# A change to a kernel

A Trainium2 kernel in raw Bass. Each change is traced through the code before it is run; then its result is given, and at the end why.

## The inputs

From the reference program:

~~~python
D_MODEL = 1024
BATCH = 1
SEQ = 512
DEPTH = 2
N_MEM = 256
N_MIXERS = 2
N_GLA = (DEPTH + 1) // 2
N_CONV = DEPTH // 2
GLA_HEADS = 4
GLA_DK = 128
GLA_DV = 256
GLA_QK = GLA_HEADS * GLA_DK
GLA_V = GLA_HEADS * GLA_DV
GLA_GATE_RANK = 16
GLA_GATE_NORM = 16.0
GLA_CHUNK = 64
CONV_CH = D_MODEL
CONV_WIDTH = 31
MEM_HEADS = 4
MEM_DH = 128
MEM_W = MEM_HEADS * MEM_DH
D_FF = 2816
ALPHA = (2 * DEPTH) ** 0.25
BETA = (8 * DEPTH) ** -0.25
LN_EPS = 1e-5
RMS_EPS = 1e-6
GLA_IN = 2 * GLA_QK + 2 * GLA_V + GLA_GATE_RANK + MEM_W
GLA_OUT_IN = GLA_V + MEM_W
CONV_IN = 2 * CONV_CH + MEM_W
CONV_OUT_IN = CONV_CH + MEM_W
kernel_name = "hybrid_gla_conformer_deepnorm_memory"
_drawn_inputs = setup_inputs
def setup_inputs(seed: int = 0) -> dict:
    key = jax.random.key(seed)
    ks = jax.random.split(key, 20)
    nrm = lambda k, shape, s: jax.random.normal(k, shape, jnp.float32) * s
    return {
        "x": nrm(ks[0], (BATCH, SEQ, D_MODEL), 1.0),
        "mem": nrm(ks[1], (BATCH, N_MEM, D_MODEL), 1.0),
        "ln_g": 1.0 + nrm(ks[2], (DEPTH, 3, D_MODEL), 0.01),
        "ln_b": nrm(ks[3], (DEPTH, 3, D_MODEL), 0.01),
        "ffn1_w_gu": nrm(ks[4], (DEPTH, D_MODEL, 2 * D_FF), D_MODEL ** -0.5),
        "ffn1_w_down": nrm(ks[5], (DEPTH, D_FF, D_MODEL), BETA * D_FF ** -0.5),
        "ffn2_w_gu": nrm(ks[6], (DEPTH, D_MODEL, 2 * D_FF), D_MODEL ** -0.5),
        "ffn2_w_down": nrm(ks[7], (DEPTH, D_FF, D_MODEL), BETA * D_FF ** -0.5),
        "mem_w_kv": nrm(ks[8], (DEPTH, D_MODEL, 2 * MEM_W), D_MODEL ** -0.5),
        "gla_w_in": nrm(ks[9], (N_GLA, D_MODEL, GLA_IN), D_MODEL ** -0.5),
        "gla_w_gate2": nrm(ks[10], (N_GLA, GLA_GATE_RANK, GLA_QK), GLA_GATE_RANK ** -0.5),
        "gla_b_gate": nrm(ks[11], (N_GLA, GLA_QK), 0.01),
        "gla_g_onorm": 1.0 + nrm(ks[12], (N_GLA, GLA_DV), 0.01),
        "gla_w_out": nrm(ks[13], (N_GLA, GLA_OUT_IN, D_MODEL), BETA * GLA_OUT_IN ** -0.5),
        "conv_w_in": nrm(ks[14], (N_CONV, D_MODEL, CONV_IN), D_MODEL ** -0.5),
        "conv_w_dw": nrm(ks[15], (N_CONV, CONV_WIDTH, CONV_CH), CONV_WIDTH ** -0.5),
        "conv_b_dw": nrm(ks[16], (N_CONV, CONV_CH), 0.01),
        "conv_ln_g": 1.0 + nrm(ks[17], (N_CONV, CONV_CH), 0.01),
        "conv_ln_b": nrm(ks[18], (N_CONV, CONV_CH), 0.01),
        "conv_w_out": nrm(ks[19], (N_CONV, CONV_OUT_IN, D_MODEL), BETA * CONV_OUT_IN ** -0.5),
    }
def setup_inputs(seed=0):
    import zlib
    import numpy as np
    out = dict(_drawn_inputs(seed))
    spreads = {}
    factors = {'gla_w_gate2': 3.108,
     'gla_b_gate': 24.252,
     'gla_g_onorm': 55.629,
     'conv_b_dw': 8.0,
     'conv_ln_g': 53.668,
     'conv_ln_b': 54.165,
     'mem': 3.328,
     'mem_w_kv': 3.24}
    for name, (base, spread) in spreads.items():
        noise = np.random.default_rng([zlib.crc32(name.encode()), seed]).standard_normal(out[name].shape)
        drawn = base * np.exp(spread * noise) if base else spread * noise
        out[name] = __import__('jax').numpy.asarray(drawn.astype(out[name].dtype))
    for name, factor in factors.items():
        out[name] = (out[name] * factor).astype(out[name].dtype)
    return out
~~~

## The kernel

This version passes the check below. Parts that the changes do not touch are left out, as marked.

~~~python
from contextlib import ExitStack
import concourse.bass as bass
from concourse import mybir
ALU = mybir.AluOpType
ACT = mybir.ActivationFunctionType
F32 = mybir.dt.float32
F32R = mybir.dt.float32r
I32 = mybir.dt.int32
AX_X = mybir.AxisListType.X
P = 128
SEQ = 512
D = 1024
DK = D // P
TB = SEQ // P
NMEM = 256
MB = NMEM // P
FF = 2816
FK = FF // P
HEADS = 4
# ... lines 20 to 25 left out
DEPTH = 2
ALPHA = (2 * DEPTH) ** 0.25
# ... lines 28 to 33 left out
ROW_G, ROW_B = 0, DEPTH * 3 * DK
# ... lines 35 to 37 left out
ROW_ONORM = ROW_GATE + HEADS
# ... lines 39 to 42 left out
GLA_N, GLA_OUT_N = 46, 62
CONV_N, CONV_OUT_N = 146, 160
# ... lines 45 to 47 left out
A_K, B_K = 4, 8
# ... lines 49 to 56 left out
def build(nc, a, out):
    kv_dram = nc.dram_tensor("kv_scratch", (DEPTH, P, 2048), F32, kind="Internal").ap()
    with ExitStack() as ctx:
# ... lines 60 to 73 left out
        whi = sb("whi", [P, 2, 8, 256], F32R)
# ... lines 75 to 87 left out
        ident = sb("ident", [P, P])
# ... lines 89 to 91 left out
        exp_last = sb("exp_last", [P, HEADS, NCH])
        xin, mem_in, mem_hi, mem_lo, kv_t, kv_v, rows_in, dw_in = views(
            ("xin", [P, TB, D], F32), ("mem_in", [P, MB, D], F32),
            ("mem_hi", [P, DK, NMEM], F32R), ("mem_lo", [P, DK, NMEM], F32R),
            ("kv_t", [P, DEPTH, 8, NMEM], F32), ("kv_v", [P, DEPTH, MB, 512], F32),
            ("rows_in", [ROWS, P], F32), ("dw_in", [WIDTH, D], F32))
        h_hi, h_lo = views(("h_hi", [P, FK, SEQ], F32R), ("h_lo", [P, FK, SEQ], F32R))
        qkv, mo_hi_g, mo_lo_g, qm_g, bk, ke, v_tok = views(
            ("qkv", [P, 16, SEQ], F32), ("mo_hi_g", [P, HEADS, SEQ], F32R), ("mo_lo_g", [P, HEADS, SEQ], F32R),
            ("qm_g", [P, HEADS, SEQ], F32), ("bk", [P, HEADS, SEQ], F32), ("ke", [P, HEADS, SEQ], F32),
            ("v_tok", [P, TB, D], F32))
        _, states, att0 = views(
            ("q_k", [P, 8, SEQ], F32), ("states", [P, 2, 7, 256], F32), ("att0", [P, TB, P], F32))
        _, r_act, _, y_lo, y_hi = views(
            ("q_k2", [P, 8, SEQ], F32), ("r_act", [P, 8, SEQ], F32), ("mo_qm", [P, 12, SEQ], F32),
            ("y_lo", [P, 8, SEQ], F32R), ("y_hi", [P, 8, SEQ], F32R))
        conv_in, qm_c, mo_hi_c, mo_lo_c, kv_c, pp_c, c_lo, cin_hi, cin_lo = views(
            ("conv_in", [P, DK, PAD + SEQ], F32), ("qm_c", [P, HEADS, SEQ], F32),
            ("mo_hi_c", [P, HEADS, SEQ], F32R), ("mo_lo_c", [P, HEADS, SEQ], F32R),
            ("kv_c", [P, 2048], F32), ("pp_c", [P, 2048], F32), ("c_lo", [P, DK, SEQ], F32R),
            ("cin_hi", [P, 2, PAD + SEQ], F32R), ("cin_lo", [P, 2, PAD + SEQ], F32R))
# ... lines 113 to 118 stand in the diff
        w_gate2 = act_out[0][0:RANK, :]
        uflat = u[:, :, :].rearrange("p k s -> p (k s)")
        kv_of = [uflat[:, 0:2048], kv_c[:, :]]
        pp_of = [uflat[:, 2048:4096], pp_c[:, :]]
        qm_of = [qm_g, qm_c]
        mo_hi_of, mo_lo_of = [mo_hi_g, mo_hi_c], [mo_lo_g, mo_lo_c]
        bank = [ctx.enter_context(nc.psum_tensor(f"bank{i}", [P, SEQ], F32)) for i in range(8)]
        rows_loaded, mem_loaded, x_loaded, consts, gate_w_loaded = (
            sem(n) for n in ("rows_loaded", "mem_loaded", "x_loaded", "consts", "gate_w_loaded"))
        raw_loaded = [sem("raw_loaded0"), sem("raw_loaded1")]
        hi_ready, lo_ready, w_used = sem("hi_ready"), sem("lo_ready"), sem("w_used")
        tr_done, tr_evac = sem("tr_done"), sem("tr_evac")
        mem_hi_ready, mem_ready = sem("mem_hi_ready"), sem("mem_ready")
        kv_evac, kvv_done, kvv_evac, kv_stored, kv_loaded = (
            sem(n) for n in ("kv_evac", "kvv_done", "kvv_evac", "kv_stored", "kv_loaded"))
# ... lines 134 to 140 left out
        centred, normed, affine_done, x_hi_ready, x_ready = (
            sem(n) for n in ("centred", "normed", "affine_done", "x_hi_ready", "x_ready"))
        gla_evac, z_mm, gate_act, gate_chain, vt_mm, v_evac, exps, prods = (
            sem(n) for n in ("gla_evac", "z_mm", "gate_act", "gate_chain", "vt_mm", "v_evac",
# ... lines 145 to 161 left out
        def _(sp):
            def load(n, s, src, free=None):
                if not isinstance(n, int) or n >= 2:
                    sp.wait_ge(lo_ready, n - 1 if free is None else free)
# ... lines 166 to 168 left out
            def ffn(f):
                layer, which = divmod(f, 2)
                w_gu = a["ffn1_w_gu" if which == 0 else "ffn2_w_gu"][layer].rearrange("(k p) n -> p k n", p=P)
                w_dn = a["ffn1_w_down" if which == 0 else "ffn2_w_down"][layer].rearrange("(k p) n -> p k n", p=P)
                n0 = FFN_N[f]
                with sp.Fori(0, FK // 2) as i:
                    load(n0 + 2 * i, 0, cols(w_gu, i * 256))
                    load(n0 + 2 * i + 1, 1, cols(w_gu, i * 256 + FF))
                n0 += FK
                with sp.Fori(0, 4) as p:
                    k = 0
                    for c, kc in enumerate(DOWN_K):
                        load(n0 + 4 * p + c, c % 2, cols(w_dn[:, k:k + kc, :], p * 256))
                        k += kc
            def out_proj(w, n0, free=None):
                w = w.rearrange("(k p) n -> p k n", p=P)
                wa, wb = w[:, B_K:B_K + A_K, :], w[:, 0:B_K, :]
# ... lines 186 to 193 left out
            def load_parameters():
                r0 = 0
                for name, rows in (("ln_g", DEPTH * 3 * DK), ("ln_b", DEPTH * 3 * DK), ("conv_b_dw", DK),
                                   ("conv_ln_g", DK), ("conv_ln_b", DK), ("gla_b_gate", HEADS), ("gla_g_onorm", 2)):
# ... lines 198 to 204 left out
            for layer in range(DEPTH):
                w = a["mem_w_kv"][layer].rearrange("(k p) n -> p k n", p=P)
                for c in range(4):
                    n = KV_N + 4 * layer + c
# ... lines 209 to 212 left out
            ffn(0)
            w = a["gla_w_in"][0].rearrange("(k p) n -> p k n", p=P)
            n = GLA_N
# ... lines 216 to 225 left out
            out_proj(a["gla_w_out"][0], GLA_OUT_N)
            ffn(1)
            ffn(2)
# ... lines 229 to 241 left out
            out_proj(a["conv_w_out"][0], CONV_OUT_N, free=DIAG_N)
            ffn(3)
# ... lines 244 to 250 left out
        def _(pool):
            def split_lo(n, s, kc=8, width=256, after_dve=False):
                pool.wait_ge(hi_ready, n + 1)
                if after_dve:
                    pool.wait_ge(lo_ready, n)
                nc.gpsimd.tensor_tensor(wlo[:, s, 0:kc, 0:width], raw[:, s, 0:kc, 0:width],
                                        whi[:, s, 0:kc, 0:width].bitcast(F32), ALU.subtract).then_inc(lo_ready, 1)
# ... lines 258 to 266 left out
            def rsqrt(ln):
                pool.wait_ge(var_ready, ln + 1)
                nc.gpsimd.tensor_tensor(rs, var, minus_half[:, 0:TB], ALU.pow).then_inc(rs_ready, 1)
            def ffn(f):
                n0 = FFN_N[f]
                split_lo(n0 + 2, 0, after_dve=True)
                split_lo(n0 + 3, 1)
                with pool.Fori(1, FK // 2 - 1) as i:
                    split_lo(n0 + 2 * i + 2, 0)
                    split_lo(n0 + 2 * i + 3, 1)
                down(n0 + FK)
            def down(n0):
                split_lo(n0, 0, 6)
                split_lo(n0 + 1, 1, 6)
                with pool.Fori(0, 3) as p:
                    for c in range(4):
                        split_lo(n0 + 4 * p + 2 + c, c % 2, DOWN_K[(c + 2) % 4])
                split_lo(n0 + 14, 0, 6)
                split_lo(n0 + 15, 1, 4)
            nc.gpsimd.memset(ones[:, :], 1.0).then_inc(consts, 1)
            nc.gpsimd.memset(ident[:, :], 0.0).then_inc(consts, 1)
            pool.wait_ge(consts, 2)
            nc.gpsimd.affine_select(out=ident[:, :], in_=ident[:, :], compare_op=ALU.not_equal, fill=1.0,
                                    base=0, pattern=[[-1, P]], channel_multiplier=1).then_inc(consts, 1)
            nc.gpsimd.memset(minus_half, -0.5).then_inc(consts, 1)
            for k in range(DK):
                pool.wait_ge(mem_hi_ready, 2 * k + 2)
                nc.gpsimd.tensor_tensor(mem_lo[:, k, :], kv_t[:, 0, k, :],
# ... lines 295 to 299 left out
            ffn(0)
            split_lo(GLA_N, 0, 8, P)
# ... lines 302 to 304 left out
            m = att_mask.rearrange("p (b i) -> p b i", b=TB)
            nc.gpsimd.affine_select(out=m, in_=m, compare_op=ALU.is_ge, fill=0.0, base=0,
                                    pattern=[[0, TB], [1, P]], channel_multiplier=-1).then_inc(gla_masks, 1)
            pool.wait_ge(gla_masks, 2)
            nc.gpsimd.memset(m[0:CHUNK, :, CHUNK:P], 0.0).then_inc(gla_masks, 1)
            split_lo(GLA_N + 2, 0, after_dve=True)
            split_lo(GLA_N + 3, 1, 8, P)
            with pool.Fori(0, 5) as i:
                split_lo(GLA_N + 4 + 2 * i, 0)
                split_lo(GLA_N + 5 + 2 * i, 1)
            split_lo(GLA_N + 14, 0)
            pool.wait_ge(rms_var, 1)
# ... lines 317 to 324 stand in the diff
            split_lo(FFN_N[2], 0)
            lo_of_x(LN_FFN[1], xlo, xhi)
            ffn(2)
            split_lo(CONV_N, 0)
            lo_of_x(LN_FFN[2], xlo, xhi)
            nc.gpsimd.memset(conv_in[:, :, 0:PAD], 0.0).then_inc(conv_pad, 1)
            def glu(i, c_evac):
                pool.wait_ge(conv_evac, c_evac)
                for t in range(2):
# ... lines 334 to 336 left out
            split_lo(n0 + 2, 0, after_dve=True)
            split_lo(n0 + 3, 1)
            glu(0, 4)
            split_lo(n0 + 4, 0)
            split_lo(n0 + 5, 1)
            glu(1, 8)
            split_lo(n0 + 6, 0)
            split_lo(n0 + 7, 1)
            split_lo(n0 + 8, 0)
            split_lo(n0 + 9, 1)
# ... lines 347 to 351 left out
            def diag_lo(g):
# ... lines 353 to 355 left out
                for t in range(2):
                    last = nc.gpsimd.tensor_tensor(
                        wlo[:, g % 2, 0:kc, t * P:(t + 1) * P],
                        ident[:, :].rearrange("p (a c) -> p a c", a=1).to_broadcast([P, kc, P]),
                        taps[:, :, t:t + 1].to_broadcast([P, kc, P]), ALU.mult)
                last.then_inc(lo_ready, 1)
            diag_lo(0)
            glu(2, 20)
            diag_lo(1)
            diag_lo(2)
            diag_lo(3)
            for c in range(3):
                split_lo(CONV_OUT_N + c, c % 2, (A_K, A_K, B_K)[c])
# ... lines 369 to 376 stand in the diff
            rsqrt(LN_FFN[3])
        @block.scalar
        def _(act):
            def split_hi(turn, s, kc=8, width=256, late=False):
                n = 2 * turn + s
                if isinstance(n, int) and n >= N_CHUNKS:
                    return
                if not isinstance(n, int) or n >= 2:
                    act.wait_ge(w_used, n - 1)
# ... lines 386 to 389 left out
                nc.scalar.copy(whi[:, s, 0:kc, 0:width], raw[:, s, 0:kc, 0:width]).then_inc(hi_ready, 1)
            def ffn_pair(f, i, nxt):
                t0 = FFN_N[f] // 2
                act.wait_ge(w_used, FFN_N[f] + 2 * i + 1)
                split_hi(t0 + i + 1, 0, 8 if nxt else DOWN_K[0], late=f == 3)
                for t in range(2):
                    if not isinstance(i, int) or f + i > 0:
                        act.wait_ge(h_done, FK * f + 2 * i)
                    nc.scalar.activation(act_out[t], bank[t][:, :], ACT.Silu).then_inc(silu_done, 1)
                act.wait_ge(w_used, FFN_N[f] + 2 * i + 2)
                split_hi(t0 + i + 1, 1, 8 if nxt else DOWN_K[1], late=f == 3)
                if isinstance(i, int) and f + i == 0:
                    act.wait_ge(kv_stored, 64)
                for t in range(2):
                    act.wait_ge(mul_done, FK * f + 2 * i + t + 1)
                    nc.scalar.copy(h_hi[:, bass.ds(2 * i + t, 1), :], act_out[t].rearrange("p (a s) -> p a s", a=1)).then_inc(h_hi_done, 1)
# ... lines 406 to 428 left out
            def out_proj(ln, n0):
                for q in range(2):
                    t0 = n0 // 2 + 2 * q
                    if q:
                        split_hi(t0 + 1, 0, B_K)
                    if ln == LN_GLA_OUT or q:
                        split_hi(t0 + 1, 1, B_K)
# ... lines 436 to 438 left out
                    split_hi(t0 + 2, 0, A_K if q == 0 else 8)
                    squares(ln, 2 * q + 1)
                    split_hi(t0 + 2, 1, A_K if q == 0 else 8)
# ... lines 442 to 464 left out
            def ffn(f):
                ffn_pair(f, 0, True)
                with act.Fori(1, FK // 2 - 1) as i:
                    ffn_pair(f, i, True)
                ffn_pair(f, FK // 2 - 1, False)
                down_pair(f, 0)
                with act.Fori(1, 3) as p:
                    down_pair(f, p)
                down_pair(f, 3, last=True)
                if f < 3:
                    norm(LN_FFN[f])
            def exps_of(m, h):
                g = HEADS * m + h
                probs = pp_of[m][:, 0:1024].rearrange("p (b m) -> p b m", b=TB)
# ... lines 479 to 481 left out
                for b in range(TB):
# ... lines 483 to 485 left out
            def probs_back(m, h):
                g = HEADS * m + h
                probs_t = pp_of[m][:, 1024:2048].rearrange("p (b s) -> p b s", b=MB)
# ... lines 489 to 492 left out
            def mo_hi_copy(m, h):
                g = HEADS * m + h
                act.wait_ge(mo_mm, g + 1)
                nc.scalar.copy(mo_hi_of[m][:, h, :], bank[7][:, :]).then_inc(mo_hi_done, 1)
            def x_part(k0):
                for k in range(k0, k0 + 4):
                    act.wait_ge(tr_done, 1 + DK + k)
                    nc.scalar.copy(u[:, k, :], bank[4 + k % 4][:, :]).then_inc(tr_evac, 1)
                    act.wait_ge(tr_evac, 1 + k)
                    nc.scalar.copy(xhi[:, k, :], u[:, k, :]).then_inc(x_hi_ready, 1)
            for k in range(DK):
                act.wait_ge(tr_done, 1 + k)
                nc.scalar.copy(kv_t[:, 0, k, :], bank[4 + k % 4][:, 0:NMEM]).then_inc(mem_hi_ready, 1)
                act.wait_ge(mem_hi_ready, 2 * k + 1)
                nc.scalar.copy(mem_hi[:, k, :], kv_t[:, 0, k, :]).then_inc(mem_hi_ready, 1)
                if k % 4 == 3:
                    split_hi(0, k // 4)
            for n in range(8):
                act.wait_ge(w_used, n + 1)
                split_hi(n // 2 + 1, n % 2)
                for t in range(2):
                    if n == 0 and t == 0:
                        act.wait_ge(mem_ready, DK)
                    nc.scalar.copy(kv_t[:, n // 4, 2 * (n % 4) + t, :], bank[2 * (n % 2) + t][:, 0:NMEM]).then_inc(kv_evac, 1)
                if n < 2:
                    x_part(4 * n)
                if n == 2:
                    act.wait_ge(tr_done, 2 * DK + 1)
                    nc.scalar.copy(prm[:, :], bank[4][:, 0:ROWS]).then_inc(tr_evac, 1)
                    act.wait_ge(tr_done, 2 * DK + 2)
                    nc.scalar.copy(w_dw[:, :], bank[5][:, 0:DK * WIDTH]).then_inc(tr_evac, 1)
                    act.wait_ge(tr_evac, DK + 2)
                    nc.scalar.copy(w_tap_hi[:, :], w_dw[:, PE_C * WIDTH:DK * WIDTH]).then_inc(tap_split, 1)
            for j in range(4):
                act.wait_ge(kvv_done, j + 1)
                nc.scalar.copy(kv_v[:, j // 2, j % 2, :], bank[4 + j][:, :]).then_inc(kvv_evac, 1)
            act.wait_ge(kvv_evac, 4)
            for layer in range(DEPTH):
                act.dma_start(kv_dram[layer, :, 0:1024],
                              kv_t[:, layer, 0:4, :].rearrange("p h m -> p (h m)")).then_inc(kv_stored, 16)
                act.dma_start(kv_dram[layer, :, 1024:2048],
                              kv_v[:, layer, :, :].rearrange("p b e -> p (b e)")).then_inc(kv_stored, 16)
            ffn(0)
            t0, n0 = GLA_N // 2, GLA_N
            act.dma_start(w_gate2, a["gla_w_gate2"][0]).then_inc(gate_w_loaded, 16)
            def step(j, kc=8, width=256):
                act.wait_ge(w_used, GLA_N + j + 1)
                split_hi(t0 + (j + 2) // 2, j % 2, kc, width)
# ... lines 541 to 549 left out
            def decays(h):
# ... lines 551 to 553 left out
                act.wait_ge(gate_chain, 3 * HEADS + 1)
# ... lines 555 to 560 left out
            def to_sbuf(dst, b):
                nc.scalar.copy(dst, bank[b][:, :]).then_inc(gla_evac, 1)
            step(0)
            nc.scalar.copy(a_t, bank[0][0:RANK, :]).then_inc(gla_evac, 1)
            step(1, 8, P)
            to_sbuf(qm_g[:, 0, :], 2)
            gate(0)
            step(2)
            to_sbuf(qm_g[:, 1, :], 0)
            to_sbuf(qm_g[:, 2, :], 1)
            gate(1)
            step(3)
            to_sbuf(qm_g[:, 3, :], 2)
# ... lines 574 to 582 stand in the diff
                        gate(3)
                elif j:
                    mo_hi_copy(0, j // 2 - 1)
# ... lines 586 to 596 stand in the diff
            kd_evac(0)
            for h in range(HEADS):
                if h + 1 < HEADS:
                    kd_evac(h + 1)
                for e, tmp in ((0, exp_a), (1, exp_b)):
                    b = bank[2 * (h % 2) + e][:, :]
                    act.wait_ge(o_mm, 2 * h + e + 1)
                    nc.scalar.copy(u[:, 2 * h + e, :], b).then_inc(o_read, 1)
                    if h:
                        act.wait_ge(ss_done, h)
                    nc.scalar.activation(tmp, b, ACT.Square).then_inc(o_read, 1)
            for j in range(4):
                step(12 + j, 8 if j < 2 else A_K)
                for t in range(2):
                    nc.scalar.activation(r_act[:, 2 * j + t, :], bank[2 * (j % 2) + t][:, :], ACT.Silu).then_inc(gla_evac, 1)
                for k in (range(0, 4) if j == 2 else range(4, 8) if j == 3 else ()):
                    if k == 6:
                        split_hi(GLA_OUT_N // 2 + 1, 0, B_K)
                    act.wait_ge(y_ready, k + 1)
                    nc.scalar.copy(y_hi[:, k, :], u[:, k, :]).then_inc(y_hi_done, 1)
            out_proj(LN_GLA_OUT, GLA_OUT_N)
            ffn(1)
            ffn(2)
            t0 = CONV_N // 2
            def conv_step(j, kc=8):
                act.wait_ge(w_used, CONV_N + j + 1)
                split_hi(t0 + (j + 2) // 2, j % 2, kc)
            def diag_hi(g):
                act.wait_ge(w_used, DIAG_N + g - 1)
                for j in range(TAPS_K[g]):
                    for t in range(2):
                        w = w_tap_hi[:, t * WIDTH + 8 * g + j:t * WIDTH + 8 * g + j + 1].bitcast(F32)
                        last = nc.scalar.activation(whi[:, g % 2, j, t * P:(t + 1) * P], ident[:, :], ACT.Copy, scale=w)
# ... lines 630 to 654 left out
            mo_hi_copy(1, 0)
# ... lines 656 to 662 left out
            act.wait_ge(w_used, DIAG_N)
            sigmoids(3)
            diag_hi(1)
            mo_hi_copy(1, 1)
# ... lines 667 to 672 left out
            mo_hi_copy(1, 2)
            exps_of(1, 3)
            split_hi(CONV_OUT_N // 2, 0, A_K)
            probs_back(1, 3)
            split_hi(CONV_OUT_N // 2, 1, A_K)
# ... lines 678 to 681 left out
            mo_hi_copy(1, 3)
            squares(LN_CONV, 2)
            split_hi(CONV_OUT_N // 2 + 1, 0, B_K)
            squares(LN_CONV, 3)
            split_hi(CONV_OUT_N // 2 + 1, 1, B_K)
            affine(LN_CONV, c_hi, ROW_CG, ROW_CB, ACT.Silu)
            out_proj(LN_CONV_OUT, CONV_OUT_N)
            ffn(3)
            ln = LN_FFN[3]
            for k in range(DK + 1):
# ... lines 692 to 696 left out
                if k:
# ... lines 698 to 701 left out
                    nc.scalar.copy(out_tok[:, j % 4, :, :],
                                   bank[j % 4][:, :].rearrange("p (b e) -> p b e", b=TB)).then_inc(fin_evac, 1)
        @block.vector
        def _(dve):
            def split_lo(n, s, kc=8, width=256):
                dve.wait_ge(hi_ready, n + 1)
                if n:
                    dve.wait_ge(lo_ready, n)
                nc.vector.tensor_tensor(wlo[:, s, 0:kc, 0:width], raw[:, s, 0:kc, 0:width],
                                        whi[:, s, 0:kc, 0:width].bitcast(F32), ALU.subtract).then_inc(lo_ready, 1)
            def ffn_pair(f, i):
                for t in range(2):
                    dve.wait_ge(w_used, FFN_N[f] + 2 * i + 2)
                    dve.wait_ge(silu_done, FK * f + 2 * i + t + 1)
                    nc.vector.tensor_tensor(act_out[t], act_out[t], bank[2 + t][:, :], ALU.mult).then_inc(mul_done, 1)
                for t in range(2):
                    dve.wait_ge(h_hi_done, FK * f + 2 * i + t + 1)
                    nc.vector.tensor_tensor(h_lo[:, bass.ds(2 * i + t, 1), :], act_out[t].rearrange("p (a s) -> p a s", a=1),
                                            h_hi[:, bass.ds(2 * i + t, 1), :].bitcast(F32),
                                            ALU.subtract).then_inc(h_done, 1)
# ... lines 722 to 742 left out
            def residual_pair(ln, p, n_used, coef, b0=0, last=False):
                for t in range(2):
# ... lines 745 to 762 left out
                    else:
                        dve.wait_ge(w_used, n_used)
# ... lines 765 to 768 left out
                    elif not (last and t == 1):
                        add_sum(ln, d)
                if not last:
                    add_square(ln, 2 * p + 1, 1)
            def residual_ffn(ln, n0):
                residual_pair(ln, 0, n0 + 4, 0.5)
                with dve.Fori(1, 3) as p:
                    residual_pair(ln, p, n0 + 4 * p + 4, 0.5)
                residual_pair(ln, 3, n0 + 16, 0.5, last=True)
# ... lines 778 to 783 stand in the diff
                for b in range(TB):
                    last = diagonal(to, values, b)
                last.then_inc(done, 1)
            def norm(ln):
                dve.wait_ge(stats_mm, ln + 1)
                nc.vector.tensor_scalar(mean_sq, bank[5][:, 0:8], 1.0 / D, None, ALU.mult).then_inc(stat_step, 1)
                dve.wait_ge(stat_step, 3 * ln + 1)
                nc.vector.tensor_tensor(sq_mean, mean_sq[:, 0:TB], mean_sq[:, 0:TB], ALU.mult).then_inc(stat_step, 1)
                diagonal(diag_mean, mean_sq, 0)
                dve.wait_ge(stat_step, 3 * ln + 2)
                nc.vector.tensor_tensor(var, mean_sq[:, TB:2 * TB], sq_mean, ALU.subtract).then_inc(stat_step, 1)
# ... lines 795 to 814 left out
            def ffn(f):
                ffn_pair(f, 0)
                with dve.Fori(1, FK // 2) as i:
                    ffn_pair(f, i)
                residual_ffn(LN_FFN[f], FFN_N[f] + FK)
                norm(LN_FFN[f])
            def maxima(m, h):
                g = HEADS * m + h
# ... lines 823 to 829 left out
            def normalise(m, h):
                g = HEADS * m + h
                probs = pp_of[m][:, 0:1024].rearrange("p (b m) -> p b m", b=TB)
# ... lines 833 to 835 left out
                for b in range(TB):
                    nc.vector.tensor_scalar(probs[:, b, :], probs[:, b, :], inv_sum[:, b:b + 1], None,
                                            ALU.mult).then_inc(p_norm, 1)
            def probs_back(m, h):
                g = HEADS * m + h
                probs_t = pp_of[m][:, 1024:2048].rearrange("p (b s) -> p b s", b=MB)
# ... lines 842 to 845 left out
            def mo_lo_part(m, h):
                dve.wait_ge(mo_hi_done, HEADS * m + h + 1)
                nc.vector.tensor_tensor(mo_lo_of[m][:, h, :], bank[7][:, :], mo_hi_of[m][:, h, :].bitcast(F32),
                                        ALU.subtract).then_inc(mo_done, 1)
            for n in range(10):
                split_lo(n, n % 2)
            ffn(0)
            split_lo(GLA_N + 1, 1, 8, P)
# ... lines 854 to 865 left out
            def decayed(h):
                dve.wait_ge(gate_chain, 3 * HEADS + 1)
                if h == 0:
                    dve.wait_ge(gla_evac, 5 + 8)
# ... lines 870 to 876 left out
                nc.vector.scalar_tensor_tensor(out=qkv[:, h, :], in0=qkv[:, h, :], scalar=GLA_SCALE, in1=exp_a,
                                               op0=ALU.mult, op1=ALU.mult).then_inc(prods, 1)
                dve.wait_ge(exps, 4 * h + 2)
                nc.vector.tensor_tensor(ke[:, h, :], qkv[:, 4 + h, :], exp_b, ALU.mult).then_inc(prods, 1)
                dve.wait_ge(exps, 4 * h + 4)
                nc.vector.tensor_tensor(qkv[:, 4 + h, :], qkv[:, 4 + h, :], exp_a, ALU.mult).then_inc(prods, 1)
# ... lines 883 to 885 left out
            for h in range(HEADS):
# ... lines 887 to 905 left out
            def mask_att(h):
# ... lines 907 to 909 left out
                nc.vector.copy_predicated(att[h % 2], att_mask.rearrange("p (b i) -> p b i", b=TB).bitcast(I32),
                                          bank[5][:, :].rearrange("p (b i) -> p b i", b=TB)).then_inc(att_evac, 1)
            mask_att(0)
            for h in range(HEADS):
# ... lines 914 to 926 left out
                if h + 1 < HEADS:
# ... lines 928 to 933 left out
            for h in range(HEADS):
                diagonals(ke[:, h, :], rms_r[:, TB * h:TB * h + TB], rms_diag)
            for h in range(HEADS):
                dve.wait_ge(rms_bcast, h + 1)
                for k in (2 * h, 2 * h + 1):
                    g = ROW_ONORM + k % 2
                    nc.vector.scalar_tensor_tensor(out=u[:, k, :], in0=u[:, k, :], scalar=prm[:, g:g + 1],
                                                   in1=bank[4 + h][:, :], op0=ALU.mult, op1=ALU.mult).then_inc(y_scaled, 1)
                for k in (2 * h, 2 * h + 1):
                    dve.wait_ge(y_scaled, k + 1)
                    dve.wait_ge(gla_evac, 21 + k + 1)
                    nc.vector.tensor_tensor(u[:, k, :], u[:, k, :], r_act[:, k, :], ALU.mult).then_inc(y_ready, 1)
                for k in (2 * h, 2 * h + 1):
# ... lines 947 to 952 stand in the diff
            ffn(1)
            split_lo(FFN_N[2] + 1, 1)
            ffn(2)
            split_lo(CONV_N + 1, 1)
            def taps(i, between):
                dve.wait_ge(glu_done, 2 * i + 2 if i < 2 else DK)
                for j in range(WIDTH):
                    for t in range(2):
# ... lines 961 to 970 left out
                    for step, *which in between.get(j, ()):
                        step(*which)
# ... lines 973 to 1009 left out
            residual_out(LN_CONV_OUT, CONV_OUT_N)
            norm(LN_CONV_OUT)
            split_lo(FFN_N[3] + 1, 1)
            ffn(3)
        @block.tensor
        def _(pe):
            def mm3(to, s, k, t, hi, lo, start, stop):
                w = slice(t * P, t * P + P)
                nc.tensor.matmul(to, whi[:, s, k, w], hi, start=start, stop=False)
                nc.tensor.matmul(to, whi[:, s, k, w], lo, start=False, stop=False)
                return nc.tensor.matmul(to, wlo[:, s, k, w], hi, start=False, stop=stop)
            def chunk(n, s, banks, ready=None):
                pe.wait_ge(lo_ready, n + 1)
                if ready is not None:
# ... lines 1024 to 1028 left out
                last.then_inc(w_used, 1)
            def by_halves(s, banks, hi, lo, ready, start):
                for k in range(DK + 1):
                    if k < DK:
                        pe.wait_ge(x_hi_ready, ready + k + 1)
                        for t, b in enumerate(banks):
                            for half in (whi, wlo):
                                nc.tensor.matmul(bank[b][:, :], half[:, s, k, t * P:t * P + P], hi[:, k, 0:SEQ],
                                                 start=(start and k == 0 and half is whi), stop=False)
                    if k:
                        pe.wait_ge(x_ready, ready + k)
                        for t, b in enumerate(banks):
                            last = nc.tensor.matmul(bank[b][:, :], whi[:, s, k - 1, t * P:t * P + P], lo[:, k - 1, :],
                                                    start=False, stop=(k == DK))
# ... lines 1043 to 1053 stand in the diff
            def down_pair(f, p):
                ln, n = LN_FFN[f], FFN_N[f] + FK + 4 * p
                first = isinstance(p, int)
                k0 = 0
                for c, kc in enumerate(DOWN_K):
                    pe.wait_ge(lo_ready, n + c + 1)
                    if first and p == 0:
                        pe.wait_ge(h_done, FK * f + k0 + kc)
                        if c == 0:
                            pe.wait_ge(silu_done, FK * (f + 1))
                    for t in range(2):
# ... lines 1065 to 1070 left out
                        if t == 1:
                            last.then_inc(w_used, 1)
                        elif c == len(DOWN_K) - 1:
                            last.then_inc(y_even, 1)
                    k0 += kc
            def shift_sum(ln):
                pe.wait_ge(y_evac, 8 * ln + 1)
                nc.tensor.matmul(bank[4][:, :], ones[:, :], u[:, 0, :], start=True, stop=True).then_inc(shift_mm, 1)
            def column_sums(c0, x, start, stop):
                for b in range(TB):
# ... lines 1081 to 1087 stand in the diff
            def sums_u(ln):
                pe.wait_ge(u_acc, 6 * ln + 6)
                column_sums(0, usum, True, False)
# ... lines 1091 to 1112 stand in the diff
                shift_sum(LN_FFN[f])
                with pe.Fori(1, 3) as p:
                    down_pair(f, p)
                down_pair(f, 3)
                stats(LN_FFN[f], (GLA_N, FFN_N[2], CONV_N, None)[f])
            def out_a(ln, n0, p, m, mo_hi, mo_lo):
                n, b0 = n0 + 4 * (p // 2) + p % 2, 2 * (p % 2)
                pe.wait_ge(lo_ready, n + 1)
                pe.wait_ge(mo_done, HEADS * (m + 1))
                if p >= 2:
                    pe.wait_ge(y_evac, 8 * ln + 2 * (p - 2) + 2)
                for t in range(2):
                    for k in range(A_K):
                        last = mm3(bank[b0 + t][:, :], p % 2, k, t, mo_hi[:, k, :], mo_lo[:, k, :], k == 0, False)
                last.then_inc(w_used, 1)
            def out_b(ln, n0, p, y_h, y_l, base):
                n, b0 = n0 + 4 * (p // 2) + 2 + p % 2, 2 * (p % 2)
                pe.wait_ge(lo_ready, n + 1)
                if p == 0 and base is not None:
                    by_halves(0, (0, 1), y_h, y_l, base, False).then_inc(w_used, 1)
                    return
                for t in range(2):
                    for k in range(B_K):
                        if p == 0 and t == 0:
                            pe.wait_ge(y_done, k + 1)
                        if p == 3 and t == 1 and k == B_K - 1:
                            sums_u(ln)
                        last = mm3(bank[b0 + t][:, :], p % 2, k, t, y_h[:, k, :], y_l[:, k, :], False, k == B_K - 1)
                    last.then_inc(w_used if t else y_even, 1)
            def scores(m, h):
                g = HEADS * m + h
                kt = kv_of[m][:, 0:1024].rearrange("p (h m) -> p h m", h=HEADS)
# ... lines 1145 to 1147 left out
                for b in range(TB):
# ... lines 1149 to 1152 left out
            def transposes(m, h):
                g = HEADS * m + h
                probs = pp_of[m][:, 0:1024].rearrange("p (b m) -> p b m", b=TB)
# ... lines 1156 to 1159 left out
                for j in range(MB):
                    for b in range(TB):
                        last = nc.tensor.transpose(bank[6 + j][:, b * P:(b + 1) * P],
                                                   probs[:, b, j * P:(j + 1) * P], ident[:, :])
                    last.then_inc(pt_mm, 1)
            def outputs(m, h):
                g = HEADS * m + h
                v = kv_of[m][:, 1024:2048].rearrange("p (b e) -> p b e", b=MB)
                probs_t = pp_of[m][:, 1024:2048].rearrange("p (b s) -> p b s", b=MB)
                pe.wait_ge(pt_evac, 2 * g + 2)
                for j in range(MB):
                    last = nc.tensor.matmul(bank[7][:, :], v[:, j, h * P:(h + 1) * P], probs_t[:, j, :],
                                            start=(j == 0), stop=(j == MB - 1))
# ... lines 1173 to 1175 left out
            for k in range(DK):
                if k >= 4:
                    pe.wait_ge(mem_hi_ready, 2 * (k - 4) + 1)
                for b in range(MB):
                    last = nc.tensor.transpose(bank[4 + k % 4][:, b * P:(b + 1) * P], mem_in[:, b, k * P:(k + 1) * P], ident[:, :])
                last.then_inc(tr_done, 1)
            def x_part(k0):
                pe.wait_ge(x_loaded, 16)
                for k in range(k0, k0 + 4):
                    if k < 4:
                        pe.wait_ge(mem_hi_ready, 2 * (k + 4) + 1)
                    else:
                        pe.wait_ge(tr_evac, k - 3)
                    for b in range(TB):
                        last = nc.tensor.transpose(bank[4 + k % 4][:, b * P:(b + 1) * P], xin[:, b, k * P:(k + 1) * P], ident[:, :])
                    last.then_inc(tr_done, 1)
            def parameters():
                pe.wait_ge(rows_loaded, 16 * 8)
                pe.wait_ge(tr_evac, 5)
                nc.tensor.transpose(bank[4][:, 0:ROWS], rows_in[:, :], ident[0:ROWS, 0:ROWS]).then_inc(tr_done, 1)
                pe.wait_ge(tr_evac, 6)
                for k in range(DK):
                    last = nc.tensor.transpose(bank[5][:, k * WIDTH:(k + 1) * WIDTH], dw_in[:, k * P:(k + 1) * P],
                                               ident[0:WIDTH, 0:WIDTH])
                last.then_inc(tr_done, 1)
            for n in range(8):
                pe.wait_ge(lo_ready, n + 1)
                if n >= 2:
                    pe.wait_ge(kv_evac, 2 * (n - 1))
                for k in range(DK):
                    if n == 0:
                        pe.wait_ge(mem_ready, k + 1)
                    for t in range(2):
                        last = mm3(bank[2 * (n % 2) + t][:, 0:NMEM], n % 2, k, t, mem_hi[:, k, :], mem_lo[:, k, :], k == 0, k == DK - 1)
                last.then_inc(w_used, 1)
                if n < 2:
# ... lines 1212 to 1226 stand in the diff
            def qkv_chunk(j):
                pe.wait_ge(gla_evac, (4, 5)[j] if j < 2 else 5 + 2 * (j - 1))
                chunk(n0 + 4 + j, j % 2, (2 * (j % 2), 2 * (j % 2) + 1))
            chunk(n0, 0, (0,), 8 * (LN_FFN[0] + 1))
            chunk(n0 + 1, 1, (2,))
            pe.wait_ge(gla_evac, 1)
            pe.wait_ge(gate_w_loaded, 16)
            gate(0)
            chunk(n0 + 2, 0, (0, 1))
            gate(1)
            pe.wait_ge(gla_evac, 2)
# ... lines 1238 to 1253 left out
            outputs(0, 1)
            scores(0, 2)
            qkv_chunk(5)
            transposes(0, 2)
            qkv_chunk(6)
            outputs(0, 2)
            scores(0, 3)
            qkv_chunk(7)
# ... lines 1262 to 1276 stand in the diff
                if h:
                    pe.wait_ge(kdt_evac, h)
                for b in range(TB):
                    last = nc.tensor.transpose(bank[4][:, b * P:(b + 1) * P], qkv[:, 4 + h, b * P:(b + 1) * P], ident[:, :])
                last.then_inc(kdt_mm, 1)
                if h:
                    pe.wait_ge(att_evac, h)
                for b in range(TB):
                    tok = slice(b * P, (b + 1) * P)
                    last = nc.tensor.matmul(bank[5][:, tok], ke[:, h, tok], qkv[:, h, tok], start=True, stop=True)
# ... lines 1287 to 1296 left out
            pe.wait_ge(v_evac, 8)
            keys_and_att(0)
            for h in range(HEADS):
                pe.wait_ge(kdt_evac, h + 1)
                state_sums(h, range(4))
                if h + 1 < HEADS:
# ... lines 1303 to 1305 left out
                for e in range(2):
# ... lines 1307 to 1310 left out
                    for b in range(TB):
                        nc.tensor.matmul(to[:, b * P:(b + 1) * P], v_tok[:, b, cols], att[h % 2][:, b, :],
                                         start=(b == 0), stop=False, skip_group_check=True)
                    for c in range(1, NCH):
# ... lines 1315 to 1317 left out
                        last = nc.tensor.matmul(to[:, tok], states[:, h % 2, c - 1, e * P:(e + 1) * P], qkv[:, h, tok],
                                                start=False, stop=(c == NCH - 1), skip_group_check=True)
                    last.then_inc(o_mm, 1)
            for j in range(4):
                if j < 2:
                    pe.wait_ge(o_read, (12, 16)[j])
                else:
                    pe.wait_ge(gla_evac, 21 + 2 * (j - 1))
                chunk(n0 + 12 + j, j % 2, (2 * (j % 2), 2 * (j % 2) + 1))
                if j == 0:
                    for h in range(HEADS):
                        pe.wait_ge(ss_done, h + 1)
                        for b in range(TB):
                            last = nc.tensor.matmul(bank[4][:, TB * h + b:TB * h + b + 1], ke[:, h, b * P:(b + 1) * P],
                                                    ones[:, 0:1], start=True, stop=True)
                    last.then_inc(rms_mm, 1)
                if j == 1:
                    for h in range(HEADS):
                        pe.wait_ge(rms_diag, h + 1)
                        nc.tensor.matmul(bank[4 + h][:, :], ones[:, :], ke[:, h, :], start=True, stop=True).then_inc(rms_bcast, 1)
            for q in range(2):
                for p in (2 * q, 2 * q + 1):
                    if q == 0:
                        pe.wait_ge(gla_evac, 27 + 2 * p)
                    out_a(LN_GLA_OUT, GLA_OUT_N, p, 0, mo_hi_g, mo_lo_g)
                for p in (2 * q, 2 * q + 1):
                    out_b(LN_GLA_OUT, GLA_OUT_N, p, y_hi, y_lo, None)
# ... lines 1345 to 1347 left out
            ffn(1)
            ffn(2)
            n0 = CONV_N
            def diag_chunk(g):
# ... lines 1352 to 1360 left out
                last.then_inc(w_used, 1)
            def conv_chunk(j, read=None):
                if read is not None:
# ... lines 1364 to 1393 left out
            out_a(LN_CONV_OUT, CONV_OUT_N, 0, 1, mo_hi_c, mo_lo_c)
            pe.wait_ge(conv_evac, 22)
            out_a(LN_CONV_OUT, CONV_OUT_N, 1, 1, mo_hi_c, mo_lo_c)
            sums_u(LN_CONV)
            stats(LN_CONV, CONV_OUT_N + 2)
            for q in range(2):
                if q:
                    for p in (2, 3):
                        out_a(LN_CONV_OUT, CONV_OUT_N, p, 1, mo_hi_c, mo_lo_c)
                for p in (2 * q, 2 * q + 1):
                    out_b(LN_CONV_OUT, CONV_OUT_N, p, c_hi, c_lo, 8 * (LN_CONV + 1))
# ... lines 1405 to 1407 left out
            ffn(3)
            for k in range(DK):
# ... lines 1410 to 1412 left out
                for b in range(TB):
                    last = nc.tensor.transpose(bank[k % 4][:, b * P:(b + 1) * P], u[:, k, b * P:(b + 1) * P], ident[:, :])
# ... lines 1415 to 1433 left out
~~~

## The check

Each version is built for the chip and then run in the instruction-level simulator with its race detector on. The run must end, and the outputs must be finite and agree with the reference within bounds. A version can fail by a data race, a semaphore race, a deadlock, NaN or inf, wrong values, a read of memory that it has not written, or a refusal by the build. The simulator fills memory that was never written with NaN and refuses most reads of bytes that still belong to an earlier tile.

## Change 1, to the kernel above

~~~diff
--- before.py
+++ after.py
@@ -113,6 +113,7 @@
         c_hi, = views(("c_hi", [P, DK, SEQ], F32R))
         out_tok, = views(("out_tok", [P, 4, TB, P], F32))
         Z_BANK = [6, 7, 3, 4]
+        V_BANK = [4, 5, 0, 1, 4, 5, 6, 7]
         att_mask, reset, exp_a, exp_b, gate_t = usum, qsum, shift, delta, rstd
         att = [att0[:, :, :], sq[0].rearrange("p (b i) -> p b i", b=TB)]
         a_t = sq[1][0:RANK, :]
@@ -317,8 +318,9 @@
             nc.gpsimd.tensor_tensor(rms_r, rms_v, minus_half, ALU.pow).then_inc(rms_rs, 1)
             split_lo(GLA_N + 15, 1)
             with pool.Fori(0, 2) as q:
-                for c in range(4):
-                    split_lo(GLA_OUT_N + 4 * q + c, c % 2, (A_K, A_K, B_K, B_K)[c])
+                split_lo(GLA_OUT_N + 4 * q, 0, A_K)
+                split_lo(GLA_OUT_N + 4 * q + 1, 1, A_K)
+                split_lo(GLA_OUT_N + 4 * q + 3, 1, B_K, after_dve=True)
             split_lo(FFN_N[1], 0)
             lo_of_x(LN_GLA_OUT, xlo, xhi)
             ffn(1)
@@ -369,8 +371,9 @@
             rsqrt(LN_CONV)
             split_lo(CONV_OUT_N + 3, 1, B_K)
             lo_of_x(LN_CONV, c_lo, c_hi)
-            for c in range(4):
-                split_lo(CONV_OUT_N + 4 + c, c % 2, (A_K, A_K, B_K, B_K)[c])
+            split_lo(CONV_OUT_N + 4, 0, A_K)
+            split_lo(CONV_OUT_N + 5, 1, A_K)
+            split_lo(CONV_OUT_N + 7, 1, B_K, after_dve=True)
             split_lo(FFN_N[3], 0)
             lo_of_x(LN_CONV_OUT, xlo, xhi)
             ffn(3)
@@ -574,9 +577,14 @@
             gate(2)
             exps_of(0, 0)
             for j in range(8):
-                step(4 + j)
+                if j < 6:
+                    step(4 + j)
+                else:
+                    act.wait_ge(w_used, GLA_N + 4 + j + 1)
                 for t in range(2):
                     to_sbuf(qkv[:, 2 * j + t, :], 2 * (j % 2) + t)
+                if j >= 6:
+                    step(4 + j)
                 if j % 2:
                     probs_back(0, j // 2)
                     if j == 1:
@@ -586,11 +594,12 @@
                     exps_of(0, j // 2)
                 if j >= 3 and j < 7:
                     decays(j - 3)
-            mo_hi_copy(0, 3)
             for e in range(8):
+                if e == 6:
+                    mo_hi_copy(0, 3)
                 act.wait_ge(vt_mm, e + 1)
                 nc.scalar.copy(v_tok[:, :, e * P:(e + 1) * P],
-                               bank[4 + e % 4][:, :].rearrange("p (b e) -> p b e", b=TB)).then_inc(v_evac, 1)
+                               bank[V_BANK[e]][:, :].rearrange("p (b e) -> p b e", b=TB)).then_inc(v_evac, 1)
             def kd_evac(h):
                 act.wait_ge(kdt_mm, h + 1)
                 nc.scalar.copy(bk[:, h, :], bank[4][:, :]).then_inc(kdt_evac, 1)
@@ -778,6 +787,8 @@
             def residual_out(ln, n0):
                 for p in range(4):
                     residual_pair(ln, p, n0 + 4 * (p // 2) + 3 + p % 2, 1.0, b0=2 * (p % 2), last=p == 3)
+                    if p == 1:
+                        split_lo(n0 + 6, 0)
             def diagonal(to, values, b):
                 return nc.vector.tensor_scalar(to[:, b * P:(b + 1) * P], ident[:, :], values[:, b:b + 1], None, ALU.mult)
             def diagonals(to, values, done):
@@ -947,6 +958,7 @@
                     dve.wait_ge(y_hi_done, k + 1)
                     nc.vector.tensor_tensor(y_lo[:, k, :], u[:, k, :], y_hi[:, k, :].bitcast(F32),
                                             ALU.subtract).then_inc(y_done, 1)
+            split_lo(GLA_OUT_N + 2, 0)
             residual_out(LN_GLA_OUT, GLA_OUT_N)
             norm(LN_GLA_OUT)
             split_lo(FFN_N[1] + 1, 1)
@@ -1043,11 +1055,13 @@
                             if k == DK and t == 0 and not start:
                                 last.then_inc(y_even, 1)
                 return last
-            def ffn_pair(f, i):
+            def ffn_pair(f, i, between=None):
                 n = FFN_N[f] + 2 * i
                 if not isinstance(i, int):
                     pe.wait_ge(silu_done, FK * f + 2 * i)
                 chunk(n, 0, (0, 1), 8 * (LN_FFN[f] if f else 0) if isinstance(i, int) else None)
+                if between is not None:
+                    between()
                 if not isinstance(i, int):
                     pe.wait_ge(mul_done, FK * f + 2 * i)
                 chunk(n + 1, 1, (2, 3))
@@ -1081,7 +1095,6 @@
                     last = nc.tensor.matmul(bank[5][:, c0 + b:c0 + b + 1], x[:, b * P:(b + 1) * P], ones[:, 0:1],
                                             start=(start and b == 0), stop=(stop and b == TB - 1), skip_group_check=True)
                 return last
-            NB = [1, 1, 4, 4]
             def keep_busy(count, w=xhi[:, 0, 0:P], x=xhi[:, 0, :]):
                 for _ in range(count):
                     nc.tensor.matmul(bank[4][:, :], w, x, start=True, stop=True)
@@ -1091,22 +1104,22 @@
             def stats(ln, n):
                 pe.wait_ge(q_acc, 6 * ln + 6)
                 column_sums(TB, qsum, False, False)
-                keep_busy(NB[0])
+                keep_busy(1)
                 pe.wait_ge(y_evac, 8 * ln + 8)
                 column_sums(0, u[:, DK - 1, :], False, False)
-                keep_busy(NB[1])
+                keep_busy(1)
                 pe.wait_ge(sq_done, 8 * ln + 8)
                 column_sums(TB, sq[1], False, True).then_inc(stats_mm, 1)
-                keep_busy(NB[2])
+                keep_busy(4)
                 pe.wait_ge(mean_diag, ln + 1)
                 nc.tensor.matmul(bank[6][:, :], ones[:, :], diag_mean, start=True, stop=True).then_inc(bcast_mm, 1)
                 pe.wait_ge(rstd_diag, ln + 1)
                 nc.tensor.matmul(bank[7][:, :], ones[:, :], diag_rstd, start=True, stop=True).then_inc(bcast_mm, 1)
                 if n is not None:
                     pe.wait_ge(lo_ready, n + 1)
-                    keep_busy(NB[3], whi[:, 0, 0, 0:P], whi[:, 0, 0:2, :])
-            def ffn(f):
-                ffn_pair(f, 0)
+                    keep_busy(4, whi[:, 0, 0, 0:P], whi[:, 0, 0:2, :])
+            def ffn(f, between=None):
+                ffn_pair(f, 0, between)
                 with pe.Fori(1, FK // 2) as i:
                     ffn_pair(f, i)
                 down_pair(f, 0)
@@ -1212,15 +1225,16 @@
                     x_part(4 * n)
                 if n == 2:
                     parameters()
-            pe.wait_ge(kv_evac, 16)
-            pe.wait_ge(tr_evac, 10)
-            for layer in range(DEPTH):
-                for j in range(MB):
-                    for h in range(HEADS):
-                        last = nc.tensor.transpose(bank[4 + 2 * layer + j][:, h * P:(h + 1) * P],
-                                                   kv_t[:, layer, 4 + h, j * P:(j + 1) * P], ident[:, :])
-                    last.then_inc(kvv_done, 1)
-            ffn(0)
+            def kv_values():
+                pe.wait_ge(kv_evac, 16)
+                pe.wait_ge(tr_evac, 10)
+                for layer in range(DEPTH):
+                    for j in range(MB):
+                        for h in range(HEADS):
+                            last = nc.tensor.transpose(bank[4 + 2 * layer + j][:, h * P:(h + 1) * P],
+                                                       kv_t[:, layer, 4 + h, j * P:(j + 1) * P], ident[:, :])
+                        last.then_inc(kvv_done, 1)
+            ffn(0, kv_values)
             n0 = GLA_N
             def gate(h):
                 nc.tensor.matmul(bank[Z_BANK[h]][:, :], w_gate2[:, h * P:(h + 1) * P], a_t, start=True, stop=True).then_inc(z_mm, 1)
@@ -1262,15 +1276,15 @@
             transposes(0, 3)
             pe.wait_ge(p_exp, 16)
             for e in range(8):
-                pe.wait_ge(gla_evac, 5 + 8 + e + 1)
-                if e == 2:
+                pe.wait_ge(gla_evac, 5 + 8 + e + 1 if e < 2 else max(5 + 8 + e + 1, 19))
+                if 4 <= e < 6:
+                    pe.wait_ge(v_evac, e - 3)
+                if e == 6:
                     outputs(0, 3)
-                if e == 3:
+                if e == 7:
                     pe.wait_ge(mo_done, 4)
-                if e >= 4:
-                    pe.wait_ge(v_evac, e - 3)
                 for b in range(TB):
-                    last = nc.tensor.transpose(bank[4 + e % 4][:, b * P:(b + 1) * P], qkv[:, 8 + e, b * P:(b + 1) * P], ident[:, :])
+                    last = nc.tensor.transpose(bank[V_BANK[e]][:, b * P:(b + 1) * P], qkv[:, 8 + e, b * P:(b + 1) * P], ident[:, :])
                 last.then_inc(vt_mm, 1)
             def keys_and_att(h):
                 pe.wait_ge(prods, 4 * h + 4)
~~~

### Trace

1. Hunks in order.
 - Views: adds `V_BANK = [4, 5, 0, 1, 4, 5, 6, 7]`.
 - Pool, GLA out: lo splits of chunks 64 and 68 removed; 65 and 69 gain `after_dve` (`lo_ready`, wlo slots 0 and 1).
 - Pool, conv out: chunk 166 removed; 167 gains `after_dve`.
 - ACT, qkv: for j = 6, 7 the `to_sbuf` copies precede `step(4 + j)` (banks 0-3, `gla_evac`, `hi_ready`).
 - ACT, v: `mo_hi_copy(0, 3)` moves before e = 6; copies read `V_BANK[e]`.
 - DVE, `residual_out`: `split_lo(n0 + 6, 0)` after p = 1.
 - DVE: `split_lo(GLA_OUT_N + 2, 0)` after the y loop.
 - PE, `ffn_pair`/`ffn`: a `between` callback after the first chunk.
 - PE: `NB` replaced by its constants 1, 1, 4, 4.
 - PE, start: the `kv_evac` 16 and `tr_evac` 10 waits plus the kv value transposes (banks 4-7) become `kv_values`, run inside `ffn(0)`.
 - PE, v transposes: new waits and banks; `outputs(0, 3)` moves to e = 6 and the `mo_done` wait to e = 7.

2. GLA out lo splits. With GLA_OUT_N = 62, Pool does 62, 63, 65, then 66, 67, 69. DVE does 64 and 68. Can increments of `lo_ready` swap? DVE's 64 waits `lo_ready` 64 (63 is done) and raises it to 65; Pool's 65 waits `pool.wait_ge(lo_ready, n)` = 65. Pool's 66 follows 65 on its queue and raises it to 67, then 67 gives 68. DVE's 68 waits 68, and Pool's 69 waits 69. Then Pool's FFN chunk 70 follows. The sequence is total. SP reloads raw slot 0 for chunk 66 at `lo_ready` 65, after DVE's read.

3. Does DVE block itself at 64? It needs `hi_ready` 65. ACT makes that at k == 6, after `w_used` 63, which is `out_a` p = 0 at `gla_evac` 27 with lo of 62 from Pool. Nothing there needs DVE beyond its y loop. `wlo` slot 0 is free because that `w_used` 63 precedes `hi_ready` 65.

4. Does DVE block itself at 68? It needs `hi_ready` 69, so ACT needs `w_used` 67: `out_a` p = 2, which waits `y_evac` 8*ln + 2, met by pair 0, and lo of 66 by Pool. `lo_ready` 68 needs hi of 67, made after `w_used` 66, chunk 65. Pair 1's squares come before that on ACT and serve DVE's own pair 1. No cycle appears in the printed lines. Conv is alike: DVE's 166 waits 166 after Pool's 164 and 165; Pool's 167 waits 167; hi of 166 is turn 83, slot 0. The default kc = 8 equals B_K.

5. ACT qkv reorder. For j = 6 the copies still follow `act.wait_ge(w_used, GLA_N + 4 + j + 1)`, the use of chunk GLA_N + 10, so banks 0 and 1 are complete. `step(10)` then makes hi of chunk GLA_N + 12 as before, later only by two copies. `hi_ready` order is unchanged.

6. V banks. `gla_evac` is 5 before qkv, 19 after j = 6, 21 after j = 7. e = 0, 1 wait 14, 15 and use banks 4, 5 after `p_exp` 16. e = 2, 3 write banks 0, 1, last filled by qkv_chunk(6); `max(5 + 8 + e + 1, 19)` gives 19, after both copies. e = 4, 5 reuse banks 4, 5 with `v_evac` 1, 2. e = 6, bank 6: `outputs(0, 3)` just before waits `pt_evac` 8, after both probability banks are evacuated. e = 7, bank 7: `mo_done` 4 covers ACT's copy and DVE's subtract. The slice 8 + e is written at count 14 + e, which each wait reaches.

7. Cycle there? ACT copies e = 0..5 before `mo_hi_copy(0, 3)`; PE issues those six transposes before `outputs(0, 3)`, needing only `gla_evac` and `v_evac` 1, 2. ACT's earlier `probs_back(0, 3)` needs `transposes(0, 3)`, earlier on PE. It closes. The later reuse of banks 0 and 1 by the `o_mm` matmuls follows `pe.wait_ge(v_evac, 8)`.

8. The `NB` constants match each call, and `column_sums` is untouched.

9. `kv_values`. What did the moved waits protect? The kv loop writes `bank[2 * (n % 2) + t]`: n = 6 fills banks 0 and 1, n = 7 banks 2 and 3. Its own wait is `pe.wait_ge(kv_evac, 2 * (n - 1))`: at n = 2 it is 2, at n = 4 it is 6, at n = 7 it is 12. The value 12 covers evacuations of n = 0..5 only. Before the change, `pe.wait_ge(kv_evac, 16)` came next on PE and covered n = 6 and 7. Now `ffn(0, kv_values)` first runs `chunk(n, 0, (0, 1), ...)` with n = 8, into banks 0 and 1, and calls `between()` afterwards.

10. Is there another edge from ACT's reads of banks 0, 1 at n = 6 (`kv_evac` 13 and 14) to that chunk? The chunk waits `lo_ready` 9. DVE's `split_lo(8, 0)` waits `hi_ready` 9 and `lo_ready` 8. ACT's trip n = 6 is `act.wait_ge(w_used, n + 1)` = 7, then `split_hi(n // 2 + 1, n % 2)` = chunk 8, giving `hi_ready` 9, and only then `nc.scalar.copy(kv_t[...], bank[2 * (n % 2) + t][:, 0:NMEM])`. So `hi_ready` 9 is raised before the bank reads and orders nothing after them. `lo_ready` 9 does not need chunk 9's hi.

11. The x waits: ready is 0 (`8 * (LN_FFN[f] if f else 0)`), so `by_halves` waits `x_hi_ready` 1. `x_part` on ACT runs at n = 0 and n = 1, long before n = 6. The first matmul, `start=True` into bank 0, comes before any `x_ready` wait, and `x_ready` concerns x alone. The body of `chunk` is partly left out; the printed `by_halves` carries no `kv_evac` wait, and the call hands none over. The first pair has an integer i, so it skips the `silu_done` wait too.

12. So PE may write bank 0 and bank 1 over all 512 columns while ACT reads columns 0:256 of the same banks. DVE's split of chunk 8 often gives ACT time, but that is timing and no order. The Trainium skill (PSUM) says that two engines on one bank and quadrant at once is a collision, and that PSUM is to be semaphore-guarded by bank and quadrant (by bank is the simple version). Chunk 9 into banks 2, 3 is safe, as it follows `kv_evac` 16 inside `kv_values`.

13. Does the move also deadlock? ACT waits `kvv_done` before `ffn(0)`. PE reaches `kv_values` after chunk 8, whose hi was made at n = 6, and `kv_evac` 16 comes from ACT's loop. It closes. Banks 4-7 are unused by chunk 8, and `tr_evac` 10 still precedes their writes.

14. Ranking: the unordered PE write against the ACT read of banks 0 and 1 is the only fault found and is met at the first FFN chunk. The new `lo_ready` handover and V banks are ordered. The forecast is that the race detector reports a data race on bank 0 (or 1) between the FFN chunk 8 matmul and ACT's kv copy of n = 6.

Verdict before the run: it fails with a data race (chance of passing: 5 in 100).

### Result

The version failed with a data race.

~~~text
PsumBankConflict: PSUM bank conflict (core 0): PE WRITE(bank0) and the earlier Activation READ(bank0) both use PSUM bank 0, partitions 0-31, and nothing orders them: the earlier instruction is Activation instruction #57 and engine PE is only synchronized with Activation instructions through #56.
Prior Instruction I-1141 : ACT TensorCopy out=[dt.float32@kv_t_set+3072:[[4096, 128], [1, 256]]] in=[dt.float32@bank0_set:[[512, 128], [1, 256]]]  update:S[kv_evac]++1
Current Instruction I-5091 :  PE Matmult wait:S[x_hi_ready]>=1 out=[dt.float32@bank0_set:[[512, 128], [1, 512]]] in=[dt.float32r@xhi_set:[[4096, 128], [1, 512]], dt.float32r@whi_set:[[4096, 128], [1, 128]]] start_tensor_calc=True stop_tensor_calc=False tile_size=(128, 128) tile_position=(0, 0) 
~~~

## Trying a fix

Steps 9 and 10 found it: Activation #57 is the first copy of n = 6, reading bank0 into kv_t and raising kv_evac to 13; the PE line, at x_hi_ready 1, is chunk 8's first matmul. Banks 0 and 1 need kv_evac 14 before ffn(0, kv_values); chunk 9 already follows 16.

~~~diff
--- before.py
+++ after.py
@@ -1235,4 +1235,5 @@
                                                        kv_t[:, layer, 4 + h, j * P:(j + 1) * P], ident[:, :])
                         last.then_inc(kvv_done, 1)
+            pe.wait_ge(kv_evac, 14)
             ffn(0, kv_values)
             n0 = GLA_N
~~~

Count 14 covers both copies of n = 6, so chunk 8 writes banks 0 and 1 only after their reads. ACT reaches those copies with w_used 7, already issued on PE, so the wait adds no cycle. Banks 2 and 3 keep the count 16 in kv_values, still run after chunk 8. The remaining risk is a second fault in the moved lo splits or the V banks, whose counts hold in the printed lines but rest partly on left-out ones. Chance of passing: 88 in 100.

The patched version passed the check.

The run confirms that `pe.wait_ge(kv_evac, 14)` cures the race: both copies now precede chunk 8, and it adds no more order than that. The race detector ran in the simulator; the patched version was not run on a chip. Every part of change 1 stays, and chunk 8 gives up only its overlap with those two copies. No other printed place needs the wait. No run tested a hunk alone.

## Why change 1 failed

The deciding rule is in the message and on the PSUM page of the Trainium skill: two engines on one bank and quadrant need a semaphore between them. Before change 1, `kv_evac` 16 stood ahead of `ffn(0)` and protected the copies. That page measures a collision as error 1004 and mostly wrong reads, so on a chip the failing version would end with that error whenever the accesses overlap, and the copies could read wrong data then, or without overlap if the matmul wrote first; this was not run here.

The trace in hindsight. Steps 9 and 10 decided it, and step 11 named the very matmul.

Step 7 is false in "needing only `gla_evac` and `v_evac` 1, 2": `pe.wait_ge(p_exp, 16)` also stands ahead of those six transposes.

Step 11 rested partly on the left-out body of `chunk`. The message settles that no ordering hides there. Step 4 on pair 1's squares and step 6 on the exps behind `p_exp` 16 also rested partly on left-out lines: the calls `squares(ln, 2 * q + 1)` and `exps_of` are printed, but the body of `squares` and most of that of `exps_of` are not. The patched version keeps the `lo_ready` handover and the V banks, so the simulator accepts them together; the chip was not run. The trace named no second fault, and the run of the patched version showed none.

To carry over. When a block holding semaphore waits is moved past other work on an engine, recount for each PSUM bank or buffer that the newly earlier work uses whether the remaining waits cover the last conflicting access by another engine. A semaphore raised before that access on the other engine's queue does not.
